# A change to a kernel

A Trainium2 kernel in Tile. Each change is traced through the code before it is run; then its result is given, and at the end why.

## The inputs

From the reference program:

~~~python
D_MODEL = 1024
BATCH = 1
SEQ = 512
DEPTH = 1
GRID_W = 64
CTX_LEN = 256
CONV_WIDTH = D_MODEL // 2
RET_HEADS = 4
RET_HEAD_DIM = (D_MODEL - CONV_WIDTH) // RET_HEADS
RET_WIDTH = RET_HEADS * RET_HEAD_DIM
MIX_WIDTH = CONV_WIDTH + RET_WIDTH
RET_CHUNK = 128
ROPE_BASE = 10000.0
N_EXPERTS = 16
EC_CAPACITY_FACTOR = 2
D_EXPERT = 2 * D_MODEL
RMS_EPS = 1e-6
GN_EPS = 1e-6
SPLITS = (CONV_WIDTH, CONV_WIDTH, CONV_WIDTH, RET_WIDTH, RET_WIDTH, RET_WIDTH, RET_WIDTH)
IN_COLS = sum(SPLITS)
SPLIT_IDX = tuple(int(s) for s in np.cumsum(SPLITS)[:-1])
kernel_name = "hybrid_conv_retention_ec_moe_dit"
_drawn_inputs = setup_inputs
def setup_inputs(seed: int = 0) -> dict:
    key = jax.random.key(seed)
    ks = jax.random.split(key, 22)
    f32 = jnp.float32
    def nrm(k, shape, scale):
        return jax.random.normal(k, shape, f32) * scale
    decay_base = jnp.log(2.0 ** (5.0 + jnp.arange(RET_HEADS, dtype=f32)) - 1.0)
    return {
        "x": nrm(ks[0], (BATCH, SEQ, D_MODEL), 1.0),
        "c": nrm(ks[1], (BATCH, D_MODEL), 1.0),
        "ctx": nrm(ks[2], (BATCH, CTX_LEN, D_MODEL), 1.0),
        "c_ctx": nrm(ks[3], (D_MODEL,), 1.0),
        "w_ada": nrm(ks[4], (DEPTH, D_MODEL, 6 * D_MODEL), 0.5 * D_MODEL ** -0.5),
        "b_ada": nrm(ks[5], (DEPTH, 6 * D_MODEL), 0.02),
        "pre_mix_g": 1.0 + nrm(ks[6], (DEPTH, D_MODEL), 0.05),
        "post_mix_g": 1.0 + nrm(ks[7], (DEPTH, D_MODEL), 0.05),
        "pre_ffn_g": 1.0 + nrm(ks[8], (DEPTH, D_MODEL), 0.05),
        "post_ffn_g": 1.0 + nrm(ks[9], (DEPTH, D_MODEL), 0.05),
        "w_in": nrm(ks[10], (DEPTH, D_MODEL, IN_COLS), D_MODEL ** -0.5),
        "conv_w": nrm(ks[11], (DEPTH, 3, CONV_WIDTH), 3.0 ** -0.5),
        "conv_b": nrm(ks[12], (DEPTH, CONV_WIDTH), 0.02),
        "ret_decay_logit": decay_base[None, None, :] + nrm(ks[13], (DEPTH, 2, RET_HEADS), 0.1),
        "ret_norm_g": 1.0 + nrm(ks[14], (DEPTH, RET_WIDTH), 0.05),
        "w_out": nrm(ks[15], (DEPTH, MIX_WIDTH, D_MODEL), MIX_WIDTH ** -0.5),
        "w_router": nrm(ks[16], (DEPTH, D_MODEL, N_EXPERTS), D_MODEL ** -0.5),
        "b_router": nrm(ks[17], (DEPTH, N_EXPERTS), 0.01),
        "w_gate": nrm(ks[18], (DEPTH, N_EXPERTS, D_MODEL, D_EXPERT), D_MODEL ** -0.5),
        "w_up": nrm(ks[19], (DEPTH, N_EXPERTS, D_MODEL, D_EXPERT), D_MODEL ** -0.5),
        "w_down": nrm(ks[20], (DEPTH, N_EXPERTS, D_EXPERT, D_MODEL), D_EXPERT ** -0.5),
    }
def setup_inputs(seed=0):
    import zlib
    import numpy as np
    out = dict(_drawn_inputs(seed))
    spreads = {}
    factors = {'post_ffn_g': 3.822, 'conv_b': 3.106, 'b_router': 3.761}
    for name, (base, spread) in spreads.items():
        noise = np.random.default_rng([zlib.crc32(name.encode()), seed]).standard_normal(out[name].shape)
        drawn = base * np.exp(spread * noise) if base else spread * noise
        out[name] = __import__('jax').numpy.asarray(drawn.astype(out[name].dtype))
    for name, factor in factors.items():
        out[name] = (out[name] * factor).astype(out[name].dtype)
    return out
~~~

## The kernel

This version passes the check below. Parts that the changes do not touch are left out, as marked.

~~~python
import sys
from collections import deque
from contextlib import ExitStack
import numpy as np
import concourse.bass as bass
import concourse.tile as tile
from concourse import mybir
from concourse._compat import with_exitstack
F32 = mybir.dt.float32
F32R = mybir.dt.float32r
BF16 = mybir.dt.bfloat16
AF = mybir.ActivationFunctionType
# ... lines 13 to 15 left out
D = 1024
N = 512
NB = N // 128
M = 256
MB = M // 128
KC = D // 128
H = 4
HD = 128
E = 16
CAP = 64
F = 2048
GW = 64
SLOTW = 2048
KSCALE = float(HD) ** -0.5
_COLS = {}
_NCOL = 0
# ... lines 32 to 38 left out
class Plan:
    def __init__(self):
        self.on, self.shift, self.ops = True, 0.0, []
        self.writes, self.reads, self.banks, self.masks = {}, {}, set(), {}
        self.code, self.made, self.given = {}, [], 0
        self.free = {"PE": 0.0, "ACT": 0.0, "DVE": 0.0, "POOL": 0.0, "SP": 1.6}
# ... lines 45 to 70 left out
    def note(self, eng, method, real, args, kw, line):
# ... lines 72 to 80 left out
        o.n, o.eng, o.line = len(self.ops), eng, line
# ... lines 82 to 84 left out
        o.after = {}
# ... lines 86 to 113 left out
        self.ops.append(o)
    def cost(self, o, eng, method, outs, ins, args, kw):
        def width(ap):
            n = 1
            for s in ap.shape[1:]:
# ... lines 119 to 122 left out
        if eng == "PE":
# ... lines 124 to 126 left out
            elif kw.get("tile_position") is not None:
                o.us = 0.07
            elif ins[-1].dtype == F32R:
# ... lines 130 to 132 left out
        elif eng == "ACT":
            func = next((a for a in args if isinstance(a, AF)), None)
# ... lines 135 to 138 left out
            if "accum_out" in kw:
                o.us += 0.19
        elif eng == "DVE":
# ... lines 142 to 151 left out
            if "accum_out" in kw:
                o.us += 0.1
        elif eng == "POOL":
            o.us = 0.1 + 0.0025 * n
            o.port = True
        else:
            size = 4 * n * outs[0].shape[0]
            o.us, o.lag = size / 410e3, 2.1
    def order(self):
        ops, free = self.ops[self.given:], self.free
        for o in ops:
            o.next, o.left = [], 0
        ready = {e: [] for e in free}
        for o in ops:
            for q in o.after.values():
                if q.n < self.given:
                    o.ready = max(o.ready, self.lands(q, o))
                else:
                    o.left += 1
                    q.next.append(o)
            if not o.left:
                ready[o.eng].append(o)
        made = []
        while True:
            best = None
            for e, waiting in ready.items():
                for o in waiting:
                    s = max(free[e], o.ready)
# ... lines 180 to 183 left out
                    if best is None or (s, o.rank) < best[0]:
                        best = (s, o.rank), o
            if best is None:
                break
            o = best[1]
            o.at = best[0][0]
            ready[o.eng].remove(o)
            free[o.eng] = o.end = o.at + o.us
            if o.port:
                self.port = o.end
            if o.table is not None:
                self.table = o.table
            made.append(o)
            for q in o.next:
                q.left -= 1
                q.ready = max(q.ready, self.lands(o, q))
                if not q.left:
                    ready[q.eng].append(q)
        assert len(made) == len(ops)
# ... lines 203 to 205 left out
    def lands(q, o):
        return q.end + (q.lag if q.eng != o.eng or q.eng == "SP" else 0.0)
# ... lines 208 to 213 left out
        if line not in self.code:
            self.code[line] = compile("\n" * (line - 1) + "f(*a, **k)", "kernel.py", "exec")
        exec(self.code[line], {"f": getattr(real, method), "a": args, "k": kw})
class _Rank:
    def __init__(self, plan, shift, least):
        self.plan, self.new = plan, (shift, least)
    def __enter__(self):
        self.kept = self.plan.shift, self.plan.least
        self.plan.shift, self.plan.least = self.new
    def __exit__(self, *_):
        self.plan.shift, self.plan.least = self.kept
class _Engine:
    def __init__(self, plan, name, real):
        self.plan, self.name, self.real = plan, name, real
    def __getattr__(self, method):
        plan, real = self.plan, self.real
        def run(*args, **kw):
            if plan.on:
                plan.note(self.name, method, real, args, kw, sys._getframe(1).f_lineno)
            else:
                kw.pop("us", None)
                return plan.give(real, method, args, kw, sys._getframe(1).f_lineno)
# ... lines 236 to 242 stand in the diff
        ("PE", nc.tensor), ("ACT", nc.scalar), ("DVE", nc.vector), ("POOL", nc.gpsimd), ("SP", nc.sync))]
    ctx.enter_context(tc.manual_schedule())
    mm = PE.matmul
    MUL, ADD, SUB = ALU.mult, ALU.add, ALU.subtract
    const_pool = ctx.enter_context(tc.tile_pool(name="const", bufs=1))
    arena = ctx.enter_context(tc.tile_pool(name="arena", bufs=1))
    mix_sb, mix_ps = ExitStack(), ExitStack()
    tmpp = mix_sb.enter_context(tc.tile_pool(name="mixtmp", bufs=1))
    pp = mix_ps.enter_context(tc.tile_pool(name="mixps", bufs=1, space=PSUM))
    def known(t):
        plan.writes[t.tensor.name], plan.reads[t.tensor.name] = [], []
        return t
    class const:
        @staticmethod
        def tile(*a, **k):
            return known(const_pool.tile(*a, **k))
    def view(t, shape, dtype=F32):
        n = 1
        for s in shape[1:]:
            n *= s
        a = t[0:shape[0], 0:n]
        if dtype != F32:
            a = a.bitcast(dtype)
        if len(shape) == 3:
            a = a.rearrange("p (a b) -> p a b", a=shape[1])
        elif len(shape) == 4:
            a = a.rearrange("p (a b c) -> p a b c", a=shape[1], b=shape[2])
        return a
    slots = {}
    def slot(i, shape, dtype=F32):
        return view(slots[i], shape, dtype)
    def anew(*which):
        for i in which:
            slots[i] = known(arena.tile([128, SLOTW], F32, tag=f"slot{i}", name=f"slot{i}"))
    anew(*range(15))
    places = {}
    for tag, width, bufs in (("rope", 1152, 1), ("crow", 1024, 1), ("rtmp", 1024, 1), ("qk", 1024, 1), ("kc", 256, 1),
# ... lines 280 to 283 left out
        places[tag] = [known(tmpp.tile([128, width], F32, tag=f"{tag}{i}", name=tag)) for i in range(bufs)]
    turns = dict.fromkeys(places, 0)
    def tmp(tag, shape, dtype=F32):
        p = places[tag]
        turns[tag] += 1
        return view(p[(turns[tag] - 1) % len(p)], shape, dtype)
# ... lines 290 to 292 left out
    def hbank(shape=(128, 512)):
        turn_w[0] += 1
        return view(banks[(turn_w[0] - 1) % 5], shape)
    def bank(shape=(128, 512), at=None):
        if at is None:
            at = turn_m[0] % 3
            turn_m[0] += 1
        return view(banks[5 + at], shape)
    def load(i, shape, src):
        t = slot(i, shape)
        SP.dma_start(out=t, in_=src)
        return t
    sm = const.tile([128, _NCOL], F32, name="sm")
    rope = view(places["rope"][0], [128, 6, 192])
    crow = places["crow"][0]
# ... lines 308 to 310 left out
    def l_ada(i, at):
        ada[i] = load(at, [128, KC, 256], ada_d[i])
    def l_head(g, h, s):
        whead[g, h] = load(s, [128, 4, 512], wh_d[g, :, 4 * h:4 * h + 4])
    def l_part(h, q, s):
        t = whead[0, h] = slot(s, [128, 4, 512])
        SP.dma_start(out=t[:, 2 * q:2 * q + 2], in_=wh_d[0, :, 4 * h + 2 * q:4 * h + 2 * q + 2])
    def l_conv(g, h, s):
        wconv[g, h] = load(s, [128, 4, 384], wc_d[g, :, 4 * h:4 * h + 4])
    SP.dma_start(out=sm, in_=sm_d)
    for b in range(NB):
        SP.dma_start(out=xs0[b // 2][:, b % 2], in_=x_d[b * 128:(b + 1) * 128])
# ... lines 323 to 325 left out
    for b in range(MB):
        SP.dma_start(out=cxt[:, b], in_=ctx_d[b * 128:(b + 1) * 128])
# ... lines 328 to 331 left out
    def col(name):
        a, b = _COLS[name]
        return sm[:, a:b]
    ident = col("ident")
    wr = col("w_r").rearrange("p (k e) -> p k e", k=KC)
    mhalf = const.tile([128, 8], F32, name="mhalf")
    DVE.memset(mhalf, -0.5)
    warm = mhalf[:, 7:8]
    def rsqrt(out, ms, eps, ms2=None):
        if ms2 is None:
            DVE.tensor_scalar(out, ms, eps, None, op0=ADD)
        else:
            DVE.tensor_scalar(out, ms, ms2, eps, op0=ADD, op1=ADD)
        POOL.tensor_tensor(out, out, mhalf[:, :out.shape[1]], op=ALU.pow, us=0.45 + 0.15 * out.shape[1])
    crep = const.tile([128, KC, 32], F32, name="crep")
    ACT.activation(warm, mhalf[:, 0:1], AF.Silu)
# ... lines 348 to 350 left out
    DVE.tensor_scalar(b1, col("b_ada")[:, 8:16], 1.0, None, op0=ADD)
# ... lines 352 to 354 left out
    def decay_logs():
        lt = tmp("gate", [128, 4, 8])
        DVE.scalar_tensor_tensor(lt[:, 0], col("lam"), -1.0, col("lam"), op0=MUL, op1=ALU.max)
        ACT.activation(lt[:, 1], lt[:, 0], AF.Exp, scale=-1.0)
        DVE.tensor_scalar(lt[:, 2], lt[:, 1], 2.0, None, op0=ADD)
# ... lines 360 to 362 left out
        DVE.tensor_scalar(lt[:, 3], lt[:, 2], 2.0 / 17.0, 2.0 / 15.0, op0=MUL, op1=ADD)
# ... lines 364 to 375 left out
        POOL.iota(rel, [[1, 896]], base=-384, channel_multiplier=-1, allow_small_or_imprecise_dtypes=True, us=0.9)
# ... lines 377 to 391 left out
    idx = const.tile([128, NB, E], F32, name="idx")
# ... lines 393 to 396 left out
        ps = bank()
# ... lines 398 to 421 left out
        ACT.activation(hi, ps, AF.Identity, scale=sc1[:, k, s:s + 1], bias=sh1[:, k, s:s + 1])
# ... lines 423 to 425 left out
        ps = bank()
# ... lines 427 to 430 left out
        ps = bank()
# ... lines 432 to 434 left out
    def split_w(w):
        hi, lo = tmp("whi", [128, w.shape[1]], F32R), tmp("wlo", [128, w.shape[1]], F32R)
# ... lines 437 to 439 left out
    class Head:
# ... lines 441 to 444 left out
        def chunk(self, k):
            hi, lo = split_w(whead[self.g, k // 4][:, k % 4])
            xh, xl = hxh[k // 4][:, k % 4], hxl[k // 4][:, k % 4]
            first, last = k == 0, k == KC - 1
# ... lines 449 to 454 left out
            hi, lo = hi[:, 128:384], lo[:, 128:384]
# ... lines 456 to 460 left out
        def out(self):
            self.qk = qk = tmp("qk", [128, NB, 256])
            self.kc = kc = tmp("kc", [128, MB, 128])
            self.gate = tmp("gate", [128, NB, 128])
            rt = tmp("rtmp", [128, NB, 2, 128])
            self.v = v = [tmp(f"v{s}", [128, 6, 128], F32R) for s in range(2)]
            cos, sin = rope[:, :, 0:64], rope[:, :, 64:192]
            for b in range(NB):
                p = self.ph[b]
                ACT.copy(v[0][:, 2 + b], p[:, 256:384])
                ACT.activation(self.gate[:, b], p[:, 384:512], AF.Silu)
                q4 = p[:, 0:256].rearrange("p (z h e) -> p z h e", z=2, h=2)
                sn = sin[:, 2 + b].rearrange("p (h e) -> p h e", h=2).unsqueeze(1).to_broadcast([128, 2, 2, 64])
                DVE.tensor_tensor(rt[:, b].rearrange("p z (h e) -> p z h e", h=2), q4[:, :, ::-1], sn, MUL)
                DVE.tensor_tensor(qk[:, b].rearrange("p (a e) -> p a e", a=4), p[:, 0:256].rearrange("p (a e) -> p a e", a=4),
                                  cos[:, 2 + b].unsqueeze(1).to_broadcast([128, 4, 64]), MUL)
                DVE.tensor_tensor(v[1][:, 2 + b], p[:, 256:384], v[0][:, 2 + b].bitcast(F32), SUB)
            DVE.tensor_tensor(qk, qk, rt.rearrange("p b z e -> p b (z e)"), ADD)
            pc = self.pc
            ACT.copy(v[0][:, 0:2], pc[:, :, 128:256])
            k4 = pc[:, :, 0:128].rearrange("p b (h e) -> p b h e", h=2)
            o4 = kc.rearrange("p b (h e) -> p b h e", h=2)
            r4 = rt[:, 0:2, 0].rearrange("p b (h e) -> p b h e", h=2)
            DVE.tensor_tensor(r4, k4[:, :, ::-1], sin[:, 0:2].rearrange("p b (h e) -> p b h e", h=2), MUL)
            DVE.tensor_tensor(o4, k4, cos[:, 0:2].unsqueeze(2).to_broadcast([128, 2, 2, 64]), MUL)
            DVE.tensor_tensor(v[1][:, 0:2], pc[:, :, 128:256], v[0][:, 0:2].bitcast(F32), SUB)
            DVE.tensor_tensor(kc, kc, rt[:, 0:2, 0], ADD)
            return self
    mixt = {}
    def retention(hd):
        h, qk, kc, gate, v = hd.g, hd.qk, hd.kc, hd.gate, hd.v
        dl, dc, _ = decays[h]
        qt = [tmp(f"qt{s}", [128, N], F32R) for s in range(2)]
        kt = [tmp(f"kt{s}", [128, 6, 128], F32R) for s in range(2)]
        ps = bank(at=0)
# ... lines 496 to 499 left out
        for at, lo, n, src in ((1, 2, NB, lambda b: qk[:, b, 128:256]), (2, 0, MB, lambda b: kc[:, b])):
# ... lines 501 to 506 left out
        def scores(j, at):
# ... lines 508 to 511 left out
            hi, lo = tmp("shi", [128, N], F32R), tmp("slo", [128, N], F32R)
# ... lines 513 to 517 left out
        def values(j, start, stop):
            hi, lo = sc[j]
# ... lines 520 to 523 left out
        py = bank(at=2)
# ... lines 525 to 531 left out
        ps = bank((128, NB, 128), 0)
# ... lines 533 to 544 left out
        ps = bank(at=1)
# ... lines 546 to 548 left out
        hi, lo = mixt["r"][0][:, h], mixt["r"][1][:, h]
        ACT.mul(hi, ps, g)
        DVE.scalar_tensor_tensor(lo, ps, g, hi.bitcast(F32), op0=MUL, op1=SUB)
    def conv(g):
        ps = [hbank() for _ in range(3)]
        for k in range(KC):
            hi, lo = split_w(wconv[g, k // 4][:, k % 4])
# ... lines 556 to 565 left out
        ACT.activation(y, u, AF.Identity, scale=cw[:, 4 + g:5 + g], bias=col("conv_b")[:, g:g + 1])
# ... lines 567 to 570 left out
        hi, lo = mixt["c"][0][:, g], mixt["c"][1][:, g]
# ... lines 572 to 575 left out
    for _ in range(6):
        mm(banks[4], zero[:, 0:128], zero, start=True, stop=True)
    with plan.rank(1e6):
        for _ in range(16):
# ... lines 580 to 610 left out
    ring = deque((7, 6, 8))
    def weights(g, f):
        for h in range(2):
            f(g, h, ring[0])
            ring.rotate(-1)
# ... lines 616 to 618 left out
    anew(11, 12, 13, 14)
    mixt = {"c": (slot(11, [128, H, N], F32R), slot(12, [128, H, N], F32R)),
            "r": (slot(13, [128, H, N], F32R), slot(14, [128, H, N], F32R))}
    for g in range(H):
        with plan.rank(-1e5):
            hd.out()
        if g == H - 1:
            ACT.activation(warm, hd.gate[:, NB - 1, 0:1], AF.Exp, scale=0.0)
# ... lines 627 to 647 left out
    for j, i in enumerate((9, 10, ring[0], ring[1])):
        wo_raw.append(slot(i, [128, 2, D]))
        for s in range(2):
            SP.dma_start(out=wo_raw[j][:, s], in_=wo_d[128 * wo_rows[2 * j + s]:128 * wo_rows[2 * j + s] + 128])
    def wo_split(j, eng):
        wo.append([slot(i, [128, 2, D], F32R) for i in wo_at[j]])
        for s in range(2):
            t, hi, lo = wo_raw[j][:, s], wo[j][0][:, s], wo[j][1][:, s]
            ACT.copy(hi, t)
            eng.tensor_tensor(lo, t, hi.bitcast(F32), SUB)
    for j in range(3):
        wo_split(j, DVE if j else POOL)
    def wo_mm(dst, b, i, hf):
        row = wo_rows[i]
        src = mixt["c"] if row < 4 else mixt["r"]
        s = slice(128 * b, 128 * b + 128)
        ah, al = src[0][:, row % 4, s], src[1][:, row % 4, s]
        c = slice(512 * hf, 512 * hf + 512)
        wh, wl = wo[i // 2][0][:, i % 2, c], wo[i // 2][1][:, i % 2, c]
        mm(dst, ah, wh, start=(i == 0), stop=False)
        mm(dst, ah, wl, start=False, stop=False)
        mm(dst, al, wh, start=False, stop=(i == 7))
# ... lines 670 to 672 left out
    rb = const.tile([128, E], F32, name="rb")
# ... lines 674 to 676 left out
    DVE.tensor_tensor(m, m, col("b_ada")[:, 16:48], ADD)
    DVE.tensor_tensor(v1, mods[:, 0], col("post_mix"), MUL)
    DVE.tensor_tensor(v2, mods[:, 3], col("post_ffn"), MUL)
    DVE.scalar_tensor_tensor(s2, mods[:, 2], 1.0, col("pre_ffn"), op0=ADD, op1=MUL)
    ps = bank()
    for k in range(KC):
        mm(ps[:, 0:E], sh2[:, k:k + 1].to_broadcast([128, 128]), wr[:, k], start=(k == 0), stop=(k == KC - 1))
    DVE.tensor_tensor(rb, ps[:, 0:E], col("b_r"), ADD)
    for hf in range(2):
        ps = bank()
        for k in range(4):
            PE.transpose(ps[:, 128 * k:128 * k + 128], v1[:, 4 * hf + k:4 * hf + k + 1].to_broadcast([128, 128]), ident)
        ACT.copy(vbc[:, 512 * hf:512 * hf + 512], ps)
    po = [hbank() for _ in range(4)]
    for i in range(6):
        for b, hf in ((1, 1), (0, 0), (0, 1), (1, 0)):
            wo_mm(po[2 * b + hf], b, i, hf)
    plan.flush()
    anew(9, 10)
    free = deque()
    pending = deque()
    held = set()
    moe_slots = {}
    class Piece:
        def __init__(self, shape, srcs):
            self.shape, self.srcs, self.t, self.i = shape, srcs, None, None
        def load(self):
            self.i = i = free.popleft()
            if i in moe_slots:
                self.t = moe_slots[i](self.shape)
            else:
                anew(i)
                self.t = slot(i, self.shape)
            for sel, src in self.srcs:
                SP.dma_start(out=self.t if sel is None else self.t[:, sel], in_=src)
        def done(self):
            if self.i not in held:
                free.append(self.i)
                pump()
    def pump():
        while pending and free:
            pending.popleft().load()
    def queue(shape, srcs):
        p = Piece(shape, srcs)
        pending.append(p)
        return p
    wgate, wup, wdown = [], [], []
    for e in range(E):
        wgate.append([queue([128, F], [(None, wg_d[e, 128 * k:128 * k + 128])]) for k in range(8)])
        wup.append([queue([128, F], [(None, wu_d[e, 128 * k:128 * k + 128])]) for k in range(8)])
        if e < E - 1:
            if e == 0:
                late = pending.pop()
            wdown.append([queue([128, 2, D], [(None, wd_d[e, 256 * k:256 * k + 256].rearrange("(c p) d -> p c d", c=2))])
                          for k in range(8)])
# ... lines 732 to 741 stand in the diff
    for b in range(NB):
        SP.dma_start(out=xp[:, b], in_=x_d[128 * b:128 * b + 128])
    for i in ("a0", "a1", "zx", "b0", "b1", "hh"):
        moe_slots[i] = lambda shape, i=i: moe.tile(shape, F32, tag=i, name=i)
    held.update(("a0", "a1", "zx", "hh"))
    pm = {0: po[0:2], 1: po[2:4]}
    spare = hbank()
    tcount = [0]
    def tbank(shape=(128, 512)):
        tcount[0] += 1
        return view(po[(tcount[0] - 1) % 4], shape)
    hh = known(moe.tile([128, 2, D], F32, tag="hh", name="hh"))
    p_eq = known(moe.tile([128, 512], F32, tag="eq", name="p_eq"))
    p_pg = known(moe.tile([128, 1024], F32, tag="pg", name="p_pg"))
    p_pt = known(moe.tile([128, 1024], F32, tag="pt", name="p_pt"))
    p_xs = known(moe.tile([128, 1024], F32, tag="xs", name="p_xs"))
    lps = [known(moe.tile([128, 128], F32, tag=f"lp{i}", name="lp")) for i in range(2)]
    p_lo = known(moe.tile([128, 64], F32, tag="lo", name="p_lo"))
    los, sts, la = [p_lo[:, 16 * i:16 * i + 16] for i in range(2)], [p_lo[:, 32 + 4 * i:36 + 4 * i] for i in range(2)], p_lo[:, 48:64]
    ms = const.tile([128, NB, 4], F32, name="ms")
    rs1 = const.tile([128, NB], F32, name="rs1")
    rs2 = const.tile([128, NB], F32, name="rs2")
    aff = const.tile([128, NB, E], F32, name="aff")
    idy = const.tile([128, NB, E], F32, name="idy")
    hs = [slice(0, 512), slice(512, 1024)]
    wr2 = view(p_pg, [128, KC, 32])
    POOL.memset(wr2, 0.0)
    DVE.tensor_tensor(wr2[:, :, 0:E], wr, s2.unsqueeze(2).to_broadcast([128, KC, E]), MUL)
# ... lines 770 to 772 left out
    rel = view(p_xs, [128, 128])
    POOL.iota(rel, [[1, 128]], base=0, channel_multiplier=-1, allow_small_or_imprecise_dtypes=True, us=0.4)
    DVE.tensor_scalar(tri, rel, 0.0, None, op0=ALU.is_ge)
    def square(src, out):
        ACT.activation(p_eq, src, AF.Square, scale=1.0 / 32.0, accum_out=out)
    def post_half(b, hf):
        p = pm[b][hf]
        square(p, ms[:, b, hf:hf + 1])
        DVE.tensor_tensor(hh[:, 0, hs[hf]], p, vbc[:, hs[hf]], MUL)
    def post_sum(b):
        for hf in range(2):
            x = xp[:, b, hs[hf]]
            DVE.scalar_tensor_tensor(x, hh[:, 0, hs[hf]], rs1[:, b:b + 1], x, op0=MUL, op1=ADD)
            square(x, ms[:, b, 2 + hf:3 + hf])
        rsqrt(rs2[:, b:b + 1], ms[:, b, 2:3], 1e-6, ms[:, b, 3:4])
    def turned(src, xt, eng, alloc=tbank):
        for hf in range(2):
            ps = alloc((128, 4, 128))
            for k in range(4):
                kk = 4 * hf + k
                PE.transpose(ps[:, k], src[:, 128 * kk:128 * kk + 128], ident)
            if eng[hf] is ACT:
                ACT.copy(xt[:, 4 * hf:4 * hf + 4], ps)
# ... lines 796 to 799 left out
    def logits(xt, alloc=tbank):
        ps = alloc()
        for r in range(2):
            for g in range(4):
                k = 4 * r + g
                mm(ps[32 * g:32 * g + 32, 0:128], wr2[:, k], xt[:, k], start=(r == 0), stop=(r == 1),
                   tile_position=(0, 32 * g), skip_group_check=True)
        lp = lps[lcount[0] % 2]
        lcount[0] += 1
        ACT.copy(lp, ps[:, 0:128])
        o = ps[:, 128:128 + E]
        mm(o, lp, col("sel"), start=True, stop=True, skip_group_check=True)
        return o
    def softmax(b, o):
        lo, st = los[b % 2], sts[b % 2]
        DVE.scalar_tensor_tensor(lo, o, rs2[:, b:b + 1], rb, op0=MUL, op1=ADD)
        DVE.tensor_reduce(st[:, 0:1], lo, axis=AX.X, op=ALU.max, negate=True)
        ACT.activation(lo, lo, AF.Exp, bias=st[:, 0:1], accum_out=st[:, 1:2])
        DVE.reciprocal(st[:, 2:3], st[:, 1:2])
        DVE.tensor_scalar(aff[:, b], lo, st[:, 2:3], None, op0=MUL)
    ex = p_pt[0:E]
    first, work, cand, lastv = ex[:, 0:256], ex[:, 256:512], ex[:, 512:704], ex[:, 704:832]
    best, blast, low = ex[:, 832:896], ex[:, 896:960], ex[:, 960:961]
    def to_rows(b, dst, alloc=tbank):
        ps = alloc()
        PE.transpose(ps[0:E, 0:128], aff[:, b], ident)
        ACT.copy(dst, ps[0:E, 0:128])
    def fall(dst, src, n):
        cur = src
# ... lines 829 to 834 left out
    def route(b, alloc=tbank):
        o = logits(turned(xp[:, b], hh[:, 1].rearrange("p (k c) -> p k c", k=KC), (ACT, ACT), alloc), alloc)
        softmax(b, o)
    def post(b):
        for hf in range(2):
            post_half(b, hf)
        rsqrt(rs1[:, b:b + 1], ms[:, b, 0:1], 1e-6, ms[:, b, 1:2])
# ... lines 842 to 844 left out
        for b, hf in ((0, 0), (0, 1), (1, 0), (1, 1)):
# ... lines 846 to 848 left out
    for b in range(2):
        route(b)
        to_rows(b, first[:, 128 * b:128 * b + 128])
# ... lines 852 to 860 left out
    fall(cand[:, 0:64], first, 256)
    fall(best, cand, 192)
    for i in range(2, 8):
        for hf in range(2):
            wo_mm(pm[3][hf], 3, i, hf)
    with plan.rank(-1e5):
        for h in range(2):
            DVE.tensor_tensor(hh[:, 0, hs[h]], pm[3][h], vbc[:, hs[h]], MUL)
            square(pm[3][1 - h], ms[:, 3, 1 - h:2 - h])
        rsqrt(rs1[:, 3:4], ms[:, 3, 0:1], 1e-6, ms[:, 3, 1:2])
        xa = turned(xp[:, 3], view(p_xs, [128, KC, 128]), (ACT, ACT), bank)
# ... lines 872 to 876 left out
        DVE.scalar_tensor_tensor(la, ob, rs1[:, 3:4], la, op0=MUL, op1=ADD)
        softmax(3, la)
        ACT.activation(warm, sts[1][:, 2:3], AF.Silu, scale=0.0)
# ... lines 880 to 883 left out
        ps = tbank()
        tb = ps[:, 0:E]
        PE.transpose(tb, low.to_broadcast([E, 128]), ident[0:E, 0:E])
        tb = tb.unsqueeze(1).to_broadcast([128, NB, E])
        DVE.tensor_tensor(ge[:, 0], aff, tb, op=ALU.is_gt)
        DVE.tensor_tensor(ge[:, 1], aff, tb, op=ALU.is_equal)
        g2 = ge.rearrange("p s b e -> p (s b) e")
        ps = tbank()
        cum = ps[:, 0:128]
        mm(cum, tri, ge.rearrange("p s b e -> p (s b e)"), start=True, stop=False, skip_group_check=True, us=0.1)
        for f in range(7):
            n = 7 - f
            mm(cum[:, 16 * (f + 1):], ones, g2[:, f:f + 1].to_broadcast([128, n, E]), start=False, stop=(f == 6),
               skip_group_check=True, us=0.1)
        c3 = cum.rearrange("p (s b e) -> p s b e", s=2, b=NB)
        DVE.tensor_tensor(idx, c3[:, 0], ge[:, 0], MUL)
        DVE.tensor_tensor(idy, c3[:, 1], ge[:, 1], MUL)
        DVE.tensor_tensor(idx, idx, idy, ADD)
    v2b = vbc
    for hf in range(2):
        ps = tbank()
        for k in range(4):
            PE.transpose(ps[:, 128 * k:128 * k + 128], v2[:, 4 * hf + k:4 * hf + k + 1].to_broadcast([128, 128]), ident)
        ACT.copy(v2b[:, 512 * hf:512 * hf + 512], ps)
    with plan.rank(1e6):
        ps = spare
        for _ in range(40):
            mm(ps[:, 0:128], ident, xp[:, 3, 0:128], start=True, stop=True)
        for _ in range(2):
            mm(ps[:, 0:128], low.to_broadcast([E, 128]), lastv, start=True, stop=True)
        for _ in range(6):
            mm(ps[:, 0:64], ident, idx.rearrange("p b e -> p (b e)"), start=True, stop=True)
    iota = col("slot")
    LAST = E // 2 - 1
    zx, hht = [], []
    mbank = tbank
    def z_and_xs():
        t = moe.tile([128, 2, 1024], F32, tag="zx", name="zx")
        zx.extend((t[:, 0].rearrange("p (a c) -> p a c", a=2), t[:, 1].rearrange("p (a c) -> p a c", a=KC)))
    class Pair:
        def __init__(self, p):
            self.p = p
            self.pr = None
            e = 2 * p
            if p:
                self.eq = moe.tile([128, NB, 2, CAP], F32, tag="eq", name="eq")
                self.pg = moe.tile([128, NB, 4, CAP], F32, tag="pg", name="pg")
            else:
                self.eq, self.pg = view(p_eq, [128, NB, 2, CAP]), view(p_pg, [128, NB, 4, CAP])
            for b, o in [(b, o) for b in range(NB) for o in range(2)]:
                c = e + o
                DVE.tensor_scalar(self.eq[:, b, o], iota, idx[:, b, c:c + 1], rs2[:, b:b + 1], op0=ALU.is_equal, op1=MUL)
            order = ((0, 0), (1, 1), (2, 0)) if p < LAST else ((0, 0), (1, 0), (2, 1), (3, 1))
# ... lines 937 to 944 stand in the diff
                self.xs = zx[1]
            elif p:
                self.xs = moe.tile([128, KC, 128], F32, tag="xs", name="xs")
            else:
                self.xs = view(p_xs, [128, KC, 128])
        def rows(self, b, hfs=(0, 1)):
            if not self.pr:
                self.pr = [mbank(), mbank()]
            for hf in hfs:
                mm(self.pr[hf], self.eq[:, b].rearrange("p a c -> p (a c)"), xp[:, b, hs[hf]],
                   start=(b == 0), stop=(b == NB - 1))
        def rows_out(self):
            self.xr = hht[0] if hht else view(p_pt, [128, 2, 512])
            ACT.copy(self.xr[:, 0], self.pr[0])
            DVE.tensor_copy(self.xr[:, 1], self.pr[1])
        def turn(self, hf):
            ps = mbank()
            for j in range(4):
                PE.transpose(ps[:, 128 * j:128 * j + 128], self.xr[:, hf, 128 * j:128 * j + 128], ident)
            for j in range(4):
                k = 4 * hf + j
                o, i = self.xs[:, k], ps[:, 128 * j:128 * j + 128]
                if k % 2:
                    ACT.activation(o, i, AF.Identity, scale=s2[:, k:k + 1], bias=sh2[:, k:k + 1])
                else:
                    DVE.tensor_scalar(o, i, s2[:, k:k + 1], sh2[:, k:k + 1], op0=MUL, op1=ADD)
        def step(self, k):
            if k < NB:
                self.rows(k)
            elif k == 4:
                self.rows_out()
            elif k < 7:
# ... lines 977 to 983 stand in the diff
                    PE.transpose(ps[:, 128 * b:128 * b + 128], self.pg[:, b, a:a + 2].rearrange("p a c -> p (a c)"), ident)
                ACT.copy(self.pt[:, o], ps)
    pr = Pair(0)
    for hf in range(2):
        for b in range(NB):
            pr.rows(b, (hf,))
    pr.rows_out()
    pr.turn(0)
    plan.flush()
    plan.on = False
    free.extend([ring[0], ring[1], ring[2], "b0", "b1", "a0", "a1", "zx", 4, 5, 0, 2, 1, 3, 9, 10, "hh", 11, 12, 13, 14])
# ... lines 995 to 1002 stand in the diff
        DVE.tensor_tensor(a, a, ps, ADD)
    def combine(pr, z):
        if pr.p == 0:
            acc.extend(moe.tile([128, 2, D], F32, tag=f"a{i}", name="acc") for i in range(2))
        for b in range(NB):
            for hf in range(2):
                ps = mbank()
                mm(ps, pr.pt[:, hf, 128 * b:128 * b + 128], z[:, hf], start=True, stop=True)
                if pr.p == 0:
                    DVE.tensor_copy(acc[b // 2][:, b % 2, hs[hf]], ps)
                else:
                    add(b, hf, ps)
    def single(pr, z):
        for b in range(NB):
            for hf in range(2):
                ps = mbank()
# ... lines 1019 to 1025 stand in the diff
        order = [(m, k) for m in range(2) for k in range(8)]
        if e == 0:
            order = [q for q in order if ws[q[0]][q[1]].i not in held] + [q for q in order if ws[q[0]][q[1]].i in held]
        left = [[k for m, k in order if m == 0], [k for m, k in order if m == 1]]
        for m, k in order:
            w = ws[m][k]
            for i in range(2):
                for hf in range(2):
                    mm(gu[m][i][64 * hf:64 * hf + 64], pr.xs[:, k, 64 * odd:64 * odd + 64],
                       w.t[:, 512 * (2 * i + hf):512 * (2 * i + hf) + 512], start=(k == left[m][0]), stop=(k == left[m][-1]),
                       tile_position=(0, 64 * hf), skip_group_check=True)
# ... lines 1037 to 1042 stand in the diff
        hv, ht = hht
        for i in range(2):
            ACT.activation(hv[:, i], gu[0][i], AF.Silu)
            DVE.tensor_tensor(hv[:, i], hv[:, i], gu[1][i], MUL)
        if not odd:
            pr.back()
        for i in range(2):
            ps = mbank()
            for j in range(4):
                PE.transpose(ps[:, 128 * j:128 * j + 128], hv[:, i, 128 * j:128 * j + 128], ident)
            if i:
                ACT.copy(ht[:, 4:8].rearrange("p a c -> p (a c)"), ps)
            else:
                DVE.tensor_copy(ht[:, 0:4].rearrange("p a c -> p (a c)"), ps)
        def lhs(fc):
            nb, j = fc // 4, fc % 4
            return ht[:, (nb // 2) * 4 + j, 64 * (nb % 2):64 * (nb % 2) + 64]
        return lhs
    def down(e, lhs, z, swap):
        ps = mbank()
        for k in range(8):
            for c in range(2):
                fc = 2 * k + c
                for hf in range(2):
                    dh = hf ^ swap
                    mm(ps[64 * hf:64 * hf + 64], lhs(fc), wdown[e][k].t[:, c, 512 * dh:512 * dh + 512],
# ... lines 1069 to 1086 stand in the diff
        for odd in range(2):
# ... lines 1088 to 1094 stand in the diff
            if p < LAST:
                ps = down(e, lhs, z, odd)
                DVE.tensor_copy(z[0:64, odd], ps[0:64])
                ACT.copy(z[64:128, 1 - odd], ps[64:128])
            elif not odd:
                ps = down(e, lhs, z, 0)
                ACT.copy(z[:, 0], ps)
                single(pr, z)
# ... lines 1103 to 1152 stand in the diff
    def cols(v, n):
        return np.asarray(v, f).reshape(n, 128).T
    def rep(v):
        return np.broadcast_to(np.asarray(v, f).reshape(1, -1), (128, np.asarray(v).size))
    w_r = np.asarray(a["w_router"], f)[0].reshape(KC, 128, E).transpose(1, 0, 2).reshape(128, KC * E)
    sm = np.concatenate([
        cols(a["c"], 8), cols(a["c_ctx"], 8), cols(a["b_ada"], 48), cols(a["pre_mix_g"], 8), cols(a["post_mix_g"], 8),
        cols(a["pre_ffn_g"], 8), cols(a["post_ffn_g"], 8), cols(a["conv_w"], 12), cols(a["conv_b"], 4),
        cols(a["ret_norm_g"], 4), rep(a["ret_decay_logit"]), rep(a["b_router"]), w_r, np.eye(128, dtype=f),
        rep(np.arange(1, CAP + 1, dtype=f)), np.tile(np.eye(32, E, dtype=f), (4, 1))], axis=1)
    half = HD // 2
    inv = (f(1.0) / np.power(10000.0, np.arange(half) / half).astype(f)).astype(f)
    ang = np.arange(M + N, dtype=f)[:, None] * inv[None, :]
    cos, sin = np.cos(ang), np.sin(ang)
    rope = np.concatenate([cos, -sin, sin], 1).reshape(6, 128, 192).transpose(1, 0, 2)
    wa = np.asarray(a["w_ada"], f)[0]
    sec = [wa[:, 1024 * i:1024 * i + 1024] for i in range(6)]
    pieces = [np.concatenate([s[:, 128 * i:128 * i + 128] for s in sec[:2]], 1) for i in range(KC)]
    w_ada = np.stack([p.reshape(KC, 128, 256).transpose(1, 0, 2) for p in pieces])
    w_adat = wa[:, 2048:].T.reshape(8, 4, 128, D).transpose(0, 2, 1, 3)
    wi = np.asarray(a["w_in"], f)[0]
    cb, cc, cx, q, k, v, g = [wi[:, 512 * i:512 * i + 512] for i in range(7)]
    def group(parts, i):
        w = np.concatenate([t[:, 128 * i:128 * i + 128] for t in parts], 1)
# ... lines 1177 to 1185 stand in the diff
    import concourse.tile as _tile
    from concourse import mybir as _mybir
    from concourse.bass_utils import run_bass_kernel_spmd as _run
    nc = _bacc.Bacc("TRN2", target_bir_lowering=False, num_devices=1)
    laid = _layout({k: _np.asarray(v) for k, v in inputs.items()})
    arrays, args = {}, []
    for name in _INS:
        a = _np.ascontiguousarray(laid[name])
        arrays[f"in_{name}_dram"] = a
        args.append(nc.dram_tensor(f"in_{name}_dram", a.shape, _mybir.dt.from_np(a.dtype), kind="ExternalInput").ap())
    for i, (shape, dtype) in enumerate(_OUTS):
        dt = _mybir.dt.from_np(_np.dtype(dtype))
        args.append(nc.dram_tensor(f"out_{i}_dram", shape, dt, kind="ExternalOutput").ap())
    args[-1] = args[-1].rearrange("o n d -> (o n) d")
    with _tile.TileContext(nc) as tc:
        block_kernel(tc, *args)
# ... lines 1202 to 1204 left out
~~~

## The check

Each version is built for the chip and then run in the instruction-level simulator with its race detector on. The run must end, and the outputs must be finite and agree with the reference within bounds. A version can fail by a data race, a semaphore race, a deadlock, NaN or inf, wrong values, a read of memory that it has not written, or a refusal by the build. The simulator fills memory that was never written with NaN and refuses most reads of bytes that still belong to an earlier tile. Tile gives a tile its slot at its first write; tiles of one tag take their slots in the order in which the code first writes them, while other ready work may be reordered; a deadlock over slots is found when the kernel is built. The race detector takes semaphore waits and drains, with what follows from them, as order. Queue order serves between TensorE's matmuls and transposes, except in the row-tile case below; on another engine it does not order a compute instruction's write after an earlier compute instruction's read, whatever the distance. It also counts as data races, when nothing orders them, two engines on one PSUM bank and 32-partition quadrant, reads included; two matmuls from different row tiles of one tiling mode into one bank and quadrant; and two Pool instructions in which different Q7 cores both read or both write the same 16 partitions, the cores being counted from each operand's start partition. A wait on an engine's compute instruction covers its earlier compute instructions. Most reads of SBUF or PSUM bytes last written under another tensor's name are refused, padding included.

## Change 1, to the kernel above

~~~diff
--- before.py
+++ after.py
@@ -236,7 +236,7 @@
         return run
 @with_exitstack
 def block_kernel(ctx: ExitStack, tc: tile.TileContext, sm_d, crow_d, rope_d, x_d, ctx_d, ada_d, adat_d, wh_d, wc_d, wo_d,
-                 wg_d, wu_d, wd_d, out_d):
+                 wg_d, wu_d, wd_d, wl_d, out_d):
     nc = tc.nc
     plan = Plan()
     PE, ACT, DVE, POOL, SP = [plan.engine(n, e) for n, e in (
@@ -732,10 +732,10 @@
             if e == 0:
                 pending.insert(len(pending) - 7, late)
         else:
-            def src(r, n, k):
-                return wd_d[e, r:r + 128 * n, 512 * (k // 4):512 * (k // 4) + 512].rearrange("(c p) d -> p c d", c=n)
-            wdown.append([queue([128, 4, 512], [(None, src(512 * (k % 4), 4, k))]) for k in range(7)])
-            wdown[e].append(queue([128, 4, 512], [(slice(c, c + 1), src(1536 + 128 * c, 1, 7)) for c in range(4)]))
+            wdown.append([queue([128, 4, 512], [(None, wl_d[k].rearrange("p (c d) -> p c d", c=4))]) for k in range(4)])
+            q4 = [wl_d[k].rearrange("p (c d) -> p c d", c=8) for k in range(4, 8)]
+            wdown[e].extend(queue([128, 8, 256], [(None, t)]) for t in q4[:3])
+            wdown[e].append(queue([128, 8, 256], [(slice(c, c + 2), q4[3][:, c:c + 2]) for c in range(0, 8, 2)]))
     mix_sb.close()
     moe = ctx.enter_context(tc.tile_pool(name="moe", bufs=1, reuse_waits="tile"))
     xp = known(moe.tile([128, NB, D], F32, name="xp"))
@@ -937,8 +937,11 @@
             for b in range(NB):
                 for at, o in order:
                     c = e + o
-                    POOL.tensor_scalar(self.pg[:, b, at], iota, idx[:, b, c:c + 1], aff[:, b, c:c + 1],
-                                       op0=ALU.is_equal, op1=MUL)
+                    if p == LAST and o:
+                        POOL.tensor_scalar(self.pg[:, b, at], iota, idx[:, b, c:c + 1], None, op0=ALU.is_equal)
+                    else:
+                        POOL.tensor_scalar(self.pg[:, b, at], iota, idx[:, b, c:c + 1], aff[:, b, c:c + 1],
+                                           op0=ALU.is_equal, op1=MUL)
             if p % 2:
                 if not zx:
                     z_and_xs()
@@ -977,7 +980,7 @@
                 self.turn(k - 5)
         def back(self):
             self.pt = moe.tile([128, 2, N], F32, tag="pt", name="pt")
-            for o in range(2):
+            for o in range(2 if self.p < LAST else 1):
                 ps = mbank()
                 a = 2 * o if self.p == LAST else o
                 for b in range(NB):
@@ -995,8 +998,12 @@
     pump()
     mix_ps.close()
     mp = ctx.enter_context(tc.tile_pool(name="moeps", bufs=1, space=PSUM, reuse_waits="tile"))
+    in_turn = deque(range(8))
+    def bank_at(i, shape=(128, 512)):
+        return mp.tile(list(shape), F32, tag=f"b{i}", name="b")
     def mbank(shape=(128, 512)):
-        return mp.tile(list(shape), F32, tag="b", name="b", bufs=8)
+        in_turn.rotate(-1)
+        return bank_at(in_turn[-1], shape)
     acc = []
     def add(b, hf, ps):
         a = acc[b // 2][:, b % 2, hs[hf]]
@@ -1019,7 +1026,7 @@
                 q = slice(64 * hf, 64 * hf + 64)
                 mm(ps, pr.pt[q, 0, 128 * b:128 * b + 128], z[q, 0], start=True, stop=True, tile_position=(64 * hf, 0))
                 add(b, hf, ps)
-    def expert(e, pr, nxt):
+    def expert(e, pr, nxt, hook=None):
         odd = e % 2
         ws = (wgate[e], wup[e])
         gu = [[mbank(), mbank()] for _ in ws]
@@ -1037,6 +1044,8 @@
             w.done()
             if nxt is not None and m:
                 nxt.step(k)
+            if hook is not None:
+                hook(m, k)
         if not hht:
             t = moe.tile([128, 2, 1024], F32, tag="hh", name="hh")
             hht.extend((t[:, 0].rearrange("p (a c) -> p a c", a=2), t[:, 1].rearrange("p (a c) -> p a c", a=8)))
@@ -1069,18 +1078,43 @@
                        start=(fc == 0), stop=(fc == 15), tile_position=(0, 64 * hf), skip_group_check=True)
             wdown[e][k].done()
         return ps
-    def down_last(e, lhs, dh, between):
-        ps = mbank()
-        for k in range(4):
-            for c in range(4):
-                fc = 4 * k + c
-                hf = c % 2
-                mm(ps[64 * hf:64 * hf + 64], lhs(fc), wdown[e][4 * dh + k].t[:, c],
+    def down_last(e, lhs, at, pieces, cols, between):
+        ps = bank_at(in_turn[at])
+        fc = 0
+        for k in pieces:
+            for c in range(SLOTW // cols):
+                hf = fc % 2
+                mm(ps[64 * hf:64 * hf + 64, 0:cols], lhs(fc), wdown[e][k].t[:, c],
                    start=(fc < 2), stop=(fc >= 14), tile_position=(0, 64 * hf), skip_group_check=True)
-                if (k, c) in between:
-                    next(between[k, c])
-            wdown[e][4 * dh + k].done()
+                fc += 1
+                if fc in between:
+                    between[fc]()
+            wdown[e][k].done()
         return ps
+    rooms, pq = [], []
+    def room():
+        i = next(i for i in free if not isinstance(i, str))
+        free.remove(i)
+        anew(i)
+        return view(slots[i], [128, SLOTW], F32R)
+    def before_last(m, k):
+        if (m, k) == (0, 3):
+            pq.extend(in_turn.popleft() for _ in range(NB))
+            ps = bank_at(pq[2])
+            for b in range(NB):
+                mm(ps[:, 0:1], pr.pg[:, b, 2:4].rearrange("p a c -> p (a c)"), aff[:, b, E - 1:E], start=(b == 0), stop=(b == NB - 1))
+            DVE.tensor_copy(rs2[:, 0:1], ps[:, 0:1])
+        elif (m, k) == (0, 7):
+            assert not pending
+            rooms.append(room())
+            ps = bank_at(pq[3])
+            for b in range(NB):
+                PE.transpose(ps[:, 128 * b:128 * b + 128], pr.pg[:, b, 2:4].rearrange("p a c -> p (a c)"), ident)
+            ACT.copy(rooms[0][:, 0:512], ps)
+        b = {(0, 4): 0, (0, 5): 1, (1, 0): 2, (1, 2): 3}.get((m, k))
+        if b is not None:
+            pq[b] = bank_at(pq[b])
+            mm(pq[b], ident, acc[b // 2][:, b % 2, hs[1]], start=True, stop=False, skip_group_check=True)
     pr.turn(1)
     nxt = None
     for p in range(E // 2):
@@ -1088,7 +1122,7 @@
             e = 2 * p + odd
             if odd and p < LAST:
                 nxt = Pair(p + 1)
-            lhs = expert(e, pr, nxt if odd and p < LAST else None)
+            lhs = expert(e, pr, nxt if odd and p < LAST else None, before_last if e == E - 1 else None)
             if not zx:
                 z_and_xs()
             z = zx[0]
@@ -1103,50 +1137,69 @@
         if p < LAST:
             combine(pr, z)
             pr = nxt
-    def last_back(ps, b, first):
-        mm(ps, pr.pt[:, 1, 128 * b:128 * b + 128], z, start=first, stop=True, skip_group_check=True)
-    pq = [mbank() for _ in range(NB)]
-    def sums():
+    rooms.append(room())
+    one = rooms[0][:, 0:512]
+    gl = rs2[:, 0:1]
+    def scaled(ps, n, r, at):
+        hi, lo = rooms[r][:, at:at + n], rooms[r][:, at + n:at + 2 * n]
+        ACT.mul(hi, ps[:, 0:n], gl)
+        DVE.scalar_tensor_tensor(lo, ps[:, 0:n], gl, hi.bitcast(F32), op0=MUL, op1=SUB)
+        return hi, lo
+    def back(ps, b, zs, first):
+        s = slice(128 * b, 128 * b + 128)
+        for i, zp in enumerate(zs):
+            mm(ps, one[:, s], zp, start=(first and i == 0), stop=(i == 1), skip_group_check=True)
+    def rows_of(b, h):
+        return acc[b // 2][:, b % 2, hs[h]]
+    def square_of(a, out):
+        sq = moe.tile([128, 512], F32, tag="eq", name="sq")
+        ACT.activation(sq[:, 0:a.shape[1]], a, AF.Square, scale=1.0 / 32.0, accum_out=out)
+    bk = []
+    def half(b):
+        ps = bank_at(in_turn[2 + b % 2])
+        back(ps, b, za, True)
+        add(b, 0, ps)
+        square_of(rows_of(b, 0), ms[:, b, 0:1])
+        POOL.tensor_tensor(rows_of(b, 0), rows_of(b, 0), v2b[:, hs[0]], MUL)
+    def third(b):
+        p = pq[b][:, 0:256]
+        back(p, b, zb, False)
+        square_of(p, ms[:, b, 1:2])
+        DVE.tensor_tensor(p, p, v2b[:, 512:768], MUL)
+        DVE.tensor_scalar(ms[:, b, 3:4], ms[:, b, 0:1], ms[:, b, 1:2], 1e-6, op0=ADD, op1=ADD)
+    def spread(f, at):
+        return {n: (lambda b=b: f(b)) for b, n in enumerate(at)}
+    za = scaled(down_last(E - 1, lhs, 0, range(4), 512, {}), 512, 0, 512)
+    zb = scaled(down_last(E - 1, lhs, 1, range(4, 6), 256, spread(half, (4, 7, 10, 13))), 256, 1, 0)
+    zc = scaled(down_last(E - 1, lhs, 0, range(6, 8), 256, spread(third, (4, 6, 8, 10))), 256, 1, 512)
+    for i in range(2):
         for b in range(NB):
-            mm(pq[b], ident, acc[b // 2][:, b % 2, hs[1]], start=True, stop=False, skip_group_check=True)
-            yield
-    def first_half():
-        bk = [mbank(), mbank()]
-        for b in range(NB):
-            last_back(bk[b % 2], b, True)
-            add(b, 0, bk[b % 2])
-            a = acc[b // 2][:, b % 2, hs[0]]
-            sq = moe.tile([128, 512], F32, tag="eq", name="sq")
-            ACT.activation(sq, a, AF.Square, scale=1.0 / 32.0, accum_out=ms[:, b, 0:1])
-            POOL.tensor_tensor(a, a, v2b[:, hs[0]], MUL)
-            yield
-    sm_it = sums()
-    ps = down_last(E - 1, lhs, 0, {(k, 3): sm_it for k in range(4)})
-    z = zx[0][:, 0]
-    ACT.copy(z, ps)
-    fh = first_half()
-    ps = down_last(E - 1, lhs, 1, {(0, 3): fh, (1, 1): fh, (1, 3): fh, (2, 1): fh})
-    z = zx[0][:, 1]
-    DVE.tensor_copy(z, ps)
-    def finish(b):
-        for h in (1, 0):
-            a, x = acc[b // 2][:, b % 2, hs[h]], xp[:, b, hs[h]]
-            if h or b in (0, NB - 1):
-                DVE.scalar_tensor_tensor(a, a, rs1[:, b:b + 1], x, op0=MUL, op1=ADD)
-            else:
-                ACT.mul(a, a, rs1[:, b:b + 1])
-                POOL.tensor_tensor(a, a, x, ADD)
-            SP.dma_start(out=out_d[128 * b:128 * b + 128, hs[h]], in_=a)
+            mm(pq[b][:, 256:512], one[:, 128 * b:128 * b + 128], zc[i], start=False, stop=(i == 1), skip_group_check=True)
+    def gated(b):
+        p = pq[b][:, 256:512]
+        DVE.tensor_tensor(p, p, v2b[:, 768:1024], MUL)
+    def out(b, h, eng):
+        a, x, r = rows_of(b, h), xp[:, b, hs[h]], rs1[:, b:b + 1]
+        if eng is DVE:
+            DVE.scalar_tensor_tensor(a, pq[b] if h else a, r, x, op0=MUL, op1=ADD)
+        else:
+            ACT.mul(a, a, r)
+            POOL.tensor_tensor(a, a, x, ADD)
+        SP.dma_start(out=out_d[128 * b:128 * b + 128, hs[h]], in_=a)
     for b in range(NB):
-        last_back(pq[b], b, False)
-        sq = moe.tile([128, 512], F32, tag="eq", name="sq")
-        ACT.activation(sq, pq[b], AF.Square, scale=1.0 / 32.0, accum_out=ms[:, b, 1:2])
-        DVE.tensor_tensor(acc[b // 2][:, b % 2, hs[1]], pq[b], v2b[:, hs[1]], MUL)
-        rsqrt(rs1[:, b:b + 1], ms[:, b, 0:1], 1e-6, ms[:, b, 1:2])
+        square_of(pq[b][:, 256:512], ms[:, b, 2:3])
+        ACT.activation(rs1[:, b:b + 1], ms[:, b, 2:3], AF.Identity, bias=ms[:, b, 3:4])
+        POOL.tensor_tensor(rs1[:, b:b + 1], rs1[:, b:b + 1], mhalf[:, 0:1], op=ALU.pow)
+        gated(b)
         if b:
-            finish(b - 1)
-    finish(NB - 1)
-_INS = ["sm", "crow", "rope", "x", "ctx", "w_ada", "w_adat", "w_head", "w_conv", "w_out", "w_gate", "w_up", "w_down"]
+            out(b - 1, 1, DVE)
+        if b == 2:
+            out(0, 0, ACT)
+    out(1, 0, ACT)
+    out(2, 0, DVE)
+    out(3, 1, DVE)
+    out(3, 0, DVE)
+_INS = ["sm", "crow", "rope", "x", "ctx", "w_ada", "w_adat", "w_head", "w_conv", "w_out", "w_gate", "w_up", "w_down", "w_last"]
 _OUTS = [((1, N, D), "float32")]
 def _layout(a):
     f = np.float32
@@ -1177,9 +1230,14 @@
         return w.reshape(KC, 128, w.shape[1]).transpose(1, 0, 2)
     w_head = np.stack([group((q, k, v, g), i) for i in range(4)])
     w_conv = np.stack([group((cc, cx, cb), i) for i in range(4)])
+    wd = np.asarray(a["w_down"], f)[0]
+    wl = [wd[E - 1, 512 * i:512 * i + 512, 0:512].reshape(4, 128, 512) for i in range(4)]
+    wl += [wd[E - 1, 1024 * i:1024 * i + 1024, c:c + 256].reshape(8, 128, 256) for c in (512, 768) for i in range(2)]
+    w_last = np.stack([t.transpose(1, 0, 2).reshape(128, 2048) for t in wl])
     return {
         "sm": sm, "crow": rep(a["c"]), "rope": rope, "x": a["x"][0], "ctx": a["ctx"][0], "w_ada": w_ada, "w_adat": w_adat, "w_head": w_head, "w_conv": w_conv,
-        "w_out": a["w_out"][0], "w_gate": a["w_gate"][0], "w_up": a["w_up"][0], "w_down": a["w_down"][0]}
+        "w_out": a["w_out"][0], "w_gate": a["w_gate"][0], "w_up": a["w_up"][0], "w_down": wd[:E - 1],
+        "w_last": w_last}
 def kernel(**inputs):
     import numpy as _np
     import concourse.bacc as _bacc
~~~

### Trace

1. The diff in order.
 - The signature gains `wl_d`.
 - Expert 15's down pieces come from `wl_d`: four `[128, 4, 512]`, four `[128, 8, 256]`.
 - `Pair` 7 writes `pg[:, :, 2:4]` as 0/1.
 - `back` makes one transpose half for pair 7.
 - PSUM tag `b` (bufs 8) becomes tags `b0..b7`, one buffer each, turned by `in_turn`.
 - `expert` gains `hook`.
 - `down_last` takes a bank, pieces and a width.
 - `room` claims an arena slot; `before_last` takes four banks into `pq`.
 - The tail is rewritten with `scaled`, `half`, `third`, `gated`, `out`.
 - `_INS` and `_layout` gain `w_last`; `w_down` keeps 15 experts.

2. Argument and layout order. `_INS` ends `"w_gate", "w_up", "w_down", "w_last"`; the signature ends `wg_d, wu_d, wd_d, wl_d, out_d`. They match. `wd_d[e]` is now read only under `e < E - 1`, so index 14 is the last of 15. `wl[0..3]` hold rows 512i and columns 0:512, chunk c being rows 512i+128c. That is fc = 4k+c. `wl[4], wl[5]` hold columns 512:768 for row halves 0 and 1, `wl[6], wl[7]` columns 768:1024. Chunk c of the second half is fc 8+c, as `down_last` counts it. Every piece is 128×2048, the size of `SLOTW`. The four DMAs of the last piece cover c = 0:2, 2:4, 4:6, 6:8, so it is fully written.

3. Bank turning. `mbank` rotates left and takes the last entry: the first call gives bank 0, the next 1, and so on. At expert 15, `gu` takes four banks, which are then the last four entries. At (0,3) `popleft` four times removes the other four, leaving `[g00, g01, g10, g11]`. Could a popped bank still be needed? Its last users are tiles of `single` for expert 14, each read by the DVE in `add`; the new tile of the same tag waits for that release. The two hv transposes then take g00 and g01, whose gate values were read by Silu just before. `in_turn` ends as `[g10, g11, g00, g01]`. `down_last` at 0 uses g10, at 1 uses g11, `half` alternates g00/g01, and the third call uses g10 after `scaled` read it. No call needs a tile whose reader comes later in program order, so no slot cycle forms.

4. `pq` holds integers at first. (0,3) uses `bank_at(pq[2])` for the gate column and (0,7) `bank_at(pq[3])` for the transposes. The sums replace entries at (0,4)→0, (0,5)→1, (1,0)→2, (1,2)→3. Entry 2 becomes a tile after its integer use, entry 3 likewise. The DVE copy and the ACT copy read those temporary tiles before they are replaced. All keys occur, since for e = 15 `order` is unfiltered.

5. Does `room` find a numeric slot at (0,7), and is `pending` empty? The printed list has 21 places; a0, a1, zx, hh never return, leaving 17. Expert 0 frees in the order ring×3, b0, b1, 4, 5, 0, 2, 1, 3, 9, 10, 11, 12, 13, 14. Piece 21+j then takes entry j mod 17. There are 384 pieces; the last is j = 362, entry 5. It is loaded when j = 345, piece 366, finishes: gate k = 6 of expert 15. So `pending` is empty at k = 7. Piece 367 (j = 346, entry 6) frees slot 5, a number. `w.done()` stands before the hook, so the slot is present. The second `room` runs after the up pieces free entries 7 to 14, the first being slot 0. Closed, on the printed list.

6. Contents of the rooms. `rooms[0]` 0:512 is written by `ACT.copy`, 512:1024 and 1024:1536 by `scaled` for za. `rooms[1]` has zb at 0:256 and 256:512, zc at 512:768 and 768:1024. Each read range was written under that same tile. All are F32R on both matmul sides, written through F32R views. A 0/1 entry is exact, and hi plus lo keeps precision.

7. Gate arithmetic. Pair 7's `order` puts o = 1 in positions 2 and 3, so `pg[:, b, 2:4]` is two copies of the expert 15 selection. The matmul with `aff[:, b, E - 1:E]` over four blocks gives each of 128 slot rows its gate. Rows 0:64 of the down output hold even fc, 64:128 odd fc; scaling both and contracting over K = 128 adds them. `rs2[:, 0:1]` is overwritten, but its last other reader is `Pair(7)`'s eq, issued earlier. `pt[:, 1]` is no longer read; `single` uses `pt[q, 0]`.

8. Accumulation in `pq[b]`. The identity matmul writes all 512 columns with `start=True`. `third` adds zb to 0:256, ACT squares, then `DVE.tensor_tensor(p, p, v2b[:, 512:768], MUL)` rewrites those columns. The zc matmuls add to 256:512 with `start=False`. The Trainium skill's PSUM page says VectorE writes leave the written bits alone and a matmul without the first flag adds where the bit is set. The bits of 256:512 were set by the identity matmul, and no later start touches that bank. The sum is therefore kept.

9. Is PE on 256:512 a bank conflict with ACT or DVE on 0:256? They are one tile, and Tile orders same-bank accesses of two engines within a tensor even for disjoint columns. The same closes ACT's square beside DVE's multiply. Each DVE instruction there has one PSUM tensor input and one SBUF input.

10. The norm. Squares scaled by 1/32 cover 0:512 (`half`), 512:768 (`third`) and 768:1024 (tail), all before the gain. `ms[:, b, 3]` is the first two plus 1e-6; ACT adds it as bias, Pool raises to -0.5. Pool touches only SBUF. `out` covers (0,1), (1,1), (2,1), (0,0), (1,0), (2,0), (3,1), (3,0): eight tiles, each once. Column half 0 was multiplied by `v2b` on Pool, half 1 in PSUM.

11. Callbacks. fc is incremented before the test, so 4, 7, 10, 13 and 4, 6, 8, 10 all fire within 16. `half` reads za, `third` reads zb, both assigned before their call. `square_of` writes only the part of `sq` it names and nothing reads it. `ps[:, 0:n]` with n = 256 stays inside the columns written.

12. No fault stands. The riskiest new access is the late zc accumulation into a bank the DVE has rewritten, closed by `start=True, stop=False` over all 512 columns and `start=False` thereafter. Next is the `room` at (0,7), closed by the slot count. The forecast is a pass; the remaining doubt is the builder's view of the new operands and the unseen lines.

Verdict before the run: it passes the check (chance of passing: 82 in 100).

### Result

The version passed the check. It also gave the right result on a Trainium2 chip.

## Why change 1 passed

A near version deadlocked:

~~~text
DeadlockException: Deadlock detected!
Tile b_6110 (needed by I-6111, InstMatmult from kernel.py::1151) is waiting for a slot of tag 'b0' of pool 'moeps' (bufs=1); all of that tag's slots are held by b_6075.
If the tiles on a line above must be live at the same time, raise bufs= for their tag or give some of them another tag.
  line 1258, in kernel: with _tile.TileContext(nc) as tc:
~~~

From that version to this one:

~~~diff
--- before.py
+++ after.py
@@ -1079,6 +1079,6 @@
             wdown[e][k].done()
         return ps
-    def down_last(e, lhs, pieces, cols, between):
-        ps = mbank()
+    def down_last(e, lhs, at, pieces, cols, between):
+        ps = bank_at(in_turn[at])
         fc = 0
         for k in pieces:
@@ -1157,5 +1157,5 @@
     bk = []
     def half(b):
-        ps = mbank()
+        ps = bank_at(in_turn[2 + b % 2])
         back(ps, b, za, True)
         add(b, 0, ps)
@@ -1170,7 +1170,7 @@
     def spread(f, at):
         return {n: (lambda b=b: f(b)) for b, n in enumerate(at)}
-    za = scaled(down_last(E - 1, lhs, range(4), 512, {}), 512, 0, 512)
-    zb = scaled(down_last(E - 1, lhs, range(4, 6), 256, spread(half, (4, 7, 10, 13))), 256, 1, 0)
-    zc = scaled(down_last(E - 1, lhs, range(6, 8), 256, spread(third, (4, 6, 8, 10))), 256, 1, 512)
+    za = scaled(down_last(E - 1, lhs, 0, range(4), 512, {}), 512, 0, 512)
+    zb = scaled(down_last(E - 1, lhs, 1, range(4, 6), 256, spread(half, (4, 7, 10, 13))), 256, 1, 0)
+    zc = scaled(down_last(E - 1, lhs, 0, range(6, 8), 256, spread(third, (4, 6, 8, 10))), 256, 1, 512)
     for i in range(2):
         for b in range(NB):
~~~

The easiest place to break is bank choice in the tail. After `pq.extend(in_turn.popleft() for _ in range(NB))`, only the four `gu` banks remain in the turn. Counting `mbank` calls in the printed loops, expert 15's `gu` takes calls 213 to 216 from zero: b5, b6, b7, b0. The two `hv` transposes take b5 and b6, leaving `[7, 0, 5, 6]`.

In the near version every tail tile came from `mbank()`. The first `down_last` took b7 and the second b0; `half` then took b5, b6, b7 and, on its fourth call, once the count `fc` reaches 13, b0. That call sits inside the second `down_last`, whose b0 tile still needs matmuls for fc 13 to 15 and the reads in `scaled`. These stand later in the program, and `tc.manual_schedule()` keeps each engine in that order, so the slot cannot be released: the message's b_6110 waiting on b_6075 under tag 'b0'. The message names line 1151, which is the `mm` in `back`; only `half` passes `back` a newly taken tile, so b_6110 is a tile of `half`. The line of b_6075 is not named, but by the count the holder of b0 at that point is the second `down_last`.

`bank_at(in_turn[2 + b % 2])` keeps `half` on b5 and b6, while `down_last` holds b7, b0 and again b7 after `scaled` has read it. The deciding rule comes from the message: with bufs=1, a tile cannot start while its tag's holder still has work to come.

The trace in hindsight. Step 3 decided it: "`half` alternates g00/g01" and "No call needs a tile whose reader comes later in program order" are the facts that the near version lacked. Recounted: 21 places less 4 held give 17; 384 pieces end at j = 362, entry 5; piece 367 frees slot 5; the second `room` gets slot 0.

Step 12 names the late zc accumulation as the riskiest access, with the room second, and passes over the `half` banks that broke the near version. The passed check settles the doubts that step 12 left open (the new operands and the unseen lines), and the right result on the chip agrees with step 8 (adding to columns of a bank whose other columns the DVE has rewritten). No step rested on a guess; step 5 relies on the printed list.

To carry over. When banks get one tag each with one buffer and some are taken out of the rotation, list by number the bank that each call gets, and check that a callback inside an open accumulation never lands on the accumulating bank.
